# A change to a kernel

A Trainium2 kernel in raw Bass. Each change is traced through the code before it is run; then its result is given, and at the end why.

## The inputs

From the reference program:

~~~python
D_MODEL = 1024
BATCH = 1
SEQ = 512
DEPTH = 2
PLE_DIM = 256
MLA_HEADS = 8
MLA_NOPE = 64
MLA_ROPE = 32
MLA_V = 64
MLA_QK = MLA_NOPE + MLA_ROPE
MLA_Q_LORA = 384
MLA_KV_LORA = 128
ROPE_THETA = 10000.0
Q_BLOCK = 128
FNET_GROUPS = 4
GQA_Q_HEADS = 8
GQA_KV_HEADS = 2
GQA_GROUP = GQA_Q_HEADS // GQA_KV_HEADS
GQA_HEAD_DIM = 64
WINDOW = 128
WIN_BLOCK = 128
FFN_DIM = -(-8 * D_MODEL // (3 * 256)) * 256
RMS_EPS = 1e-6
IN_SPLITS = (MLA_Q_LORA, MLA_KV_LORA, MLA_ROPE,
             GQA_Q_HEADS * GQA_HEAD_DIM, GQA_KV_HEADS * GQA_HEAD_DIM, GQA_KV_HEADS * GQA_HEAD_DIM,
             D_MODEL, D_MODEL, D_MODEL)
IN_COLS = sum(IN_SPLITS)
HEAD_DIM = 64
A_HEADS = 8
B_HEADS = 4
DILATED_CONFIGS = ((128, 1), (512, 4), (2048, 16))
MAX_WINDOW = 2048
A_WIDTH = A_HEADS * HEAD_DIM
B_QK_WIDTH = B_HEADS * 2 * HEAD_DIM
B_V_WIDTH = B_HEADS * 2 * HEAD_DIM
ATTN_IN = 3 * A_WIDTH + 2 * B_QK_WIDTH + B_V_WIDTH
ATTN_OUT = A_WIDTH + B_V_WIDTH
LRU_WIDTH = D_MODEL
def setup_inputs(seed=0):
    out = dict(first_inputs(seed))
    for name, value in second_inputs(seed + 1).items():
        if name != "x":
            out[name + "_2"] = value
    return out
def setup_inputs(seed=0):
    import zlib
    import numpy as np
    out = dict(_drawn_inputs(seed))
    spreads = {}
    factors = {'mla_q_norm': 4.023,
     'gqa_sink': 5.316,
     'attn_norm_2': 6.695,
     'a_q_norm_2': 8.0,
     'a_k_norm_2': 8.0,
     'b_q_norm_2': 8.0,
     'b_k_norm_2': 8.0,
     'b_sub_norm_2': 8.0,
     'b_lam_q1_2': 7.848,
     'b_lam_k1_2': 8.0,
     'rec_norm_2': 8.0,
     'rec_conv_b_2': 5.307,
     'rec_gate_a_b_2': 58.297,
     'rec_gate_x_b_2': 56.971,
     'ffn_norm_2': 5.825,
     'ffn_conv_b_2': 8.0}
    for name, (base, spread) in spreads.items():
        noise = np.random.default_rng([zlib.crc32(name.encode()), seed]).standard_normal(out[name].shape)
        drawn = base * np.exp(spread * noise) if base else spread * noise
        out[name] = __import__('jax').numpy.asarray(drawn.astype(out[name].dtype))
    for name, factor in factors.items():
        out[name] = (out[name] * factor).astype(out[name].dtype)
    return out
~~~

## The kernel

This version passes the check below. Parts that the changes do not touch are left out, as marked.

~~~python
from contextlib import ExitStack
import numpy as np
import concourse.bass as bass
from concourse import mybir
P = 128
SEQ = 512
ST = SEQ // P
DM = 1024
DT = DM // P
LAYERS = 2
FFN1 = 2816
FT1 = FFN1 // P
# ... lines 13 to 46 left out
CHUNK_STEPS = 16
STEPS_QKV = 6 * CHUNK_STEPS
def by_step(*firsts):
    return {step: n for n, step in enumerate(firsts)}
QK_TURNED = {23: (0, 1), 24: (2, 3), 39: (4, 5), 41: (6, 7), 71: (8, 9), 72: (10, 11), 87: (12, 13), 89: (14, 15)}
SCORED = by_step(25, 28, 30, 33, 35, 38, 40, 43, 45, 48, 50, 53, 55, 58, 60, 63, 74, 76, 78, 81, 83, 86, 88, 91, 93, 95)
MAP_TURNED = {33: 0, 35: 1, 38: 2, 40: 3, 43: 4, 45: 5, 48: 6, 50: 7, 53: 8, 55: 9, 58: 10, 60: 11, 63: 12, 65: 13, 68: 14, 70: 15, 81: 16, 83: 17, 86: 18, 88: 19, 91: 20, 93: 21, 95: 22}
MULTIPLIED = {53: (0, 1, 2, 3), 55: (4, 5), 58: (6, 7), 60: (8, 9), 63: (10, 11), 65: (12,), 68: (13,), 70: (14,), 72: (15,)}
HEAD_DONE = by_step(53, 58, 63, 72)
SUMMED, SPREAD = by_step(57, 62, 67, 76), by_step(61, 66, 71, 79)
BIAS_MADE = {48: 0, 50: 1, 66: 2, 68: 3, 84: 4, 85: 5, 93: 6, 94: 7}
ALONE = 26
MULTIPLIED_ALONE = {26: (16, 17), 27: (18, 19), 29: (20, 21), 30: (22, 23), 31: (24, 25), 32: (26, 27), 34: (28, 29), 35: (30, 31)}
PAIR_DONE = {27: 0, 30: 1, 32: 2, 35: 3}
SLOTS = 4
SPLIT_BY_DVE = (11, 12, 14, 15)
BLOCKS = 8
# ... lines 64 to 69 stand in the diff
I32 = mybir.dt.int32
ALU = mybir.AluOpType
ACT = mybir.ActivationFunctionType
AXX = mybir.AxisListType.X
def column_plan():
    at, n = {}, 0
    names = []
    for l in range(LAYERS):
        names += [(f"norm_mix_pre{l}", DT), (f"mla_q_norm{l}", QT), (f"mla_kv_norm{l}", 1),
                  (f"norm_mix_post{l}", DT), (f"norm_ffn_pre{l}", DT), (f"norm_ffn_post{l}", DT),
                  (f"norm_ple{l}", DT), (f"gqa_sink{l}", GQA_H), (f"ffn_norm_2{l}", DT)]
        names += [(f"ffn_conv_w_2{l}_{k}", 2 * FT2) for k in range(3)] + [(f"ffn_conv_b_2{l}", 2 * FT2)]
    names += [("attn_norm_20", DT), ("a_q_norm_20", 1), ("a_k_norm_20", 1), ("b_q_norm_20", 1),
              ("b_k_norm_20", 1), ("b_sub_norm_20", 1), ("rec_norm_20", DT)]
    names += [(f"rec_conv_w_20_{k}", DT) for k in range(4)]
    names += [(f"{v}0", DT) for v in ("rec_conv_b_2", "rec_gate_a_b_2", "rec_gate_x_b_2", "rec_a_param_2")]
    for name, tiles in names:
# ... lines 87 to 152 left out
class Stage:
    def __init__(self, kind, reps, units, tiles, per, *, u0, t0, base, rb=None, width=0, where=None, src=None, dst=None,
                 gain=None, n=0, stat=False, y=None, gy=None, t=0, made=None, kt=0, first=False, last=False, op=0, mode=None,
                 heads=0, comps=1, out=None, l=0, proj=None, rope=None, qk=None, att=None, res=None, norm=None, taps=0, ahead=None, put_off=False, last_square=None):
# ... lines 157 to 161 left out
        self.first, self.last, self.op, self.mode, self.heads, self.comps = first, last, op, mode, heads, comps
        self.out, self.l, self.proj, self.rope, self.qk, self.att = out, l, proj, rope, qk, att
# ... lines 164 to 166 left out
        self.rows, self.second, self.last_square = None, None, last_square
# ... lines 168 to 185 left out
def plan():
# ... lines 187 to 189 left out
        st = Stage(kind, reps, units, tiles, dict(per), u0=at[0], t0=at[1], base=dict(count), **opt)
# ... lines 191 to 196 left out
    def norm(rb, width, where="now", ahead=None, last=None):
# ... lines 198 to 202 left out
        if last is not None:
            per |= {"others_summed": 1, "others_ready": 1}
        return add("norm", per=per, rb=rb, width=width, where=where, ahead=None if ahead is None else early(ahead), last_square=last)
# ... lines 206 to 220 left out
    def branch(kt, src, first, last, op=None, norms=(), reps=4, t=0):
        op, per = need(kt) if op is None else op, {"gate_ready": 2} | ({} if first else {"product_ready": 2})
# ... lines 223 to 225 left out
    def out_y(src, kt, y, op=None):
        n, op = -(-kt // BLOCKS), need(kt) if op is None else op
# ... lines 228 to 236 left out
    def attention(mode, groups, out, **opt):
# ... lines 238 to 242 left out
        per |= {"gqa": {"scores_read": n, "bias_ready": n, "sinks_negated": 1}, "mla": {"max_ready": n, "scores_hi_ready": 2 * n // ST, "scores_lo_ready": 2 * n // ST}}[mode]
        host.att = add("carried", per=per, mode=mode, heads=groups, out=out, **opt)
# ... lines 245 to 256 left out
    for l in range(LAYERS):
# ... lines 258 to 269 left out
        attention("gqa", GQA_H // 2, "OC", l=l, proj=pr, made=fb)
# ... lines 271 to 282 left out
        bm.att.qk, heads.att = heads, bm.att
# ... lines 284 to 314 left out
    v.att = banded()
# ... lines 316 to 338 left out
def build(nc, wall, wnyq, xin, pin, posi, posc, cols, consts, gmask, dft, dftc, dil, lamv, out_):
    with ExitStack() as ctx:
        KB = 1024
        base = [RING]
        def place(name, shape, dt=F32, at=None):
            size = int(np.prod(shape[1:])) * 4
            if at is None:
                at = base[0]
                base[0] += -(-size // 32) * 32
            assert at + size <= nc.sbuf_usable_end, name
            return nc.alloc_sbuf_tensor_at(name, shape, dt, offset=at)
        def sem(name):
            return ctx.enter_context(nc.semaphore(name))
        MX, NM = place("MX", [P, 8]), place("NM", [P, 8])
        X = place("X", [P, DT, SEQ])
        h_at = base[0]
        HH, HL = place("HH", [P, DT, SEQ], F32R), place("HL", [P, DT, SEQ], F32R)
        YH = place("YH", [P, DT, SEQ], at=h_at + 16 * KB)
        w_at = base[0]
        WRAW = place("WRAW", [P, SLOTS, BLOCKS * P])
        WLO = place("WLO", [P, SLOTS, BLOCKS * P], F32R, at=w_at)
        WHI = place("WHI", [P, SLOTS, BLOCKS * P], F32R)
        SG = place("SG", [P, 4, SEQ])
        SQ, TM = place("SQ", [P, 2, SEQ]), place("TM", [P, 2, SEQ])
        ACC = place("ACC", [P, SEQ])
        RBX = place("RBX", [P, SEQ])
# ... lines 365 to 370 stand in the diff
        base[0] += -base[0] % LINE
        o_at = base[0]
        TDH, TDL = place("TDH", [P, 2, FGROUP], F32R), place("TDL", [P, 2, FGROUP], F32R)
        COS, SIN = place("COS", [P, SEQ]), place("SIN", [P, SEQ])
        GD = place("GD", [P, ST, 3 * P])
        s_at = o_at + 18 * KB
        DIL = place("DIL", [P, 3, SEQ], at=o_at)
        U = place("U", [P, 4, SEQ + 4], at=o_at + 6 * KB)
        LAMV = place("LAMV", [P, 4, HD], at=o_at + 17 * KB)
        LS, LT = place("LS", [P, 2], at=o_at + 16 * KB + 64), place("LT", [P, 2], at=o_at + 16 * KB + 96)
        LE = place("LE", [P, 2], at=o_at + 16 * KB + 128)
        SUBG = place("SUBG", [P, 1], at=o_at + 16 * KB + 192)
        GQ = place("GQ", [P, 2], at=o_at + 16 * KB + 160)
        SGX = place("SGX", [P, 2, SEQ], at=o_at + 14 * KB)
        WNRAW = place("WNRAW", [P, DM], at=o_at + 14 * KB)
        LR = place("LR", [P, 6, DT], at=o_at + 16 * KB + 256)
        base[0] = nc.sbuf_usable_end
        def work(name, shape, at, dt=F32):
            return place(name, shape, dt, at=s_at + int(at * KB))
# ... lines 390 to 414 left out
        PLE2 = [work("PLE20", [P, SEQ], 88), work("PLE21", [P, SEQ], 90), work("PLE22", [P, SEQ], 100), place("PLE23", [P, SEQ], at=o_at + 14 * KB)]
        QKV, PT2 = work("QKV", [P, ST, 3 * DM], 0), work("PT2", [P, TURNED // 2, SEQ], 48)
        HQ, SGY = work("HQ", [P, 16, SEQ], 64), work("SGY", [P, 2, SEQ], 96)
        BT2, UB1 = place("BT2", [P, 4, SEQ], at=o_at + 6 * KB), place("UB1", [P, SEQ], at=o_at + 14 * KB)
# ... lines 419 to 431 left out
        ps = [ctx.enter_context(nc.psum_tensor(f"ps{b}", [P, SEQ], F32)) for b in range(8)]
# ... lines 433 to 443 left out
        cst = sem("cst")
        S = {}
# ... lines 446 to 449 left out
        for st in STEPS:
            for name in st.per:
                sig(name)
        def repeat(e, st, body, peel=0):
# ... lines 454 to 466 left out
        def spans(mode, t):
            if mode == "gqa":
# ... lines 469 to 492 left out
        def probs_at(st, q, c=None):
            k = q % ring(st)
            A, s = (SG, 2 * k) if k < 2 else ((SGY, TM)[k - 2] if st.mode == "banded" else SGX, 0)
            return A[:, s:s + 2, :] if c is None else A[:, s + c, :]
        def carried(st):
            return st.kind == "carried"
        def turned_at(st, n):
            if carried(st):
                return {"gqa": PTG, "mla": PT}[st.mode][:, n % 4, :]
# ... lines 502 to 518 left out
        def previous_turn():
            order, before = ([], []), {}
            for m in range(CHUNK_STEPS, STEPS_QKV):
# ... lines 522 to 528 left out
                if m in SUMMED:
                    order[0].append(("sum", SUMMED[m]))
# ... lines 531 to 569 left out
        def qk_chunk(m):
            c = m // CHUNK_STEPS
            return QK_CHUNKS.index(c) if c in QK_CHUNKS else None
# ... lines 573 to 582 left out
        def first_of(st):
            return st.made is not None and st.made.kind == "init"
# ... lines 585 to 594 left out
        def _(sp):
            for h, u in ((None, 0), (0, None), (1, None), (2, None), (None, 1), (3, None), (4, None), (None, 2), (None, 3)):
                if u is None:
# ... lines 598 to 615 left out
        def _(pe):
            def weights(u):
                if isinstance(u, int) and u == 0:
                    pe.wait_ge(first_lo, 1)
                else:
                    pe.wait_ge(wt_lo, u)
            def three(out_, w_at, x_hi, x_lo, first, last):
                pe.matmul(out_, WHI[w_at], x_hi, start=first, stop=False)
                pe.matmul(out_, WHI[w_at], x_lo, start=False, stop=False)
                return pe.matmul(out_, WLO[w_at], x_hi, start=False, stop=last)
            def tile(st, j, k, r, src, kt, k0=0, ready=None, start=True, stop=True):
                weights(st.unit(j, r))
                s = st.unit(j) % SLOTS
                if start:
                    pe.wait_ge(bank_free[st.bank(k)], st.use(k, r))
                hi, lo = src
                for i in range(kt):
                    if ready is not None:
                        pe.wait_ge(S["operand_ready"], ready + k0 + i + 1)
# ... lines 635 to 643 stand in the diff
                pe.wait_ge(S["square_added"], st.at("square_added", 0))
                for s in range(ST):
                    mm = pe.matmul(stat_ps[:, s:s + 1], ACC[:, s * P:(s + 1) * P], ONES[:, 0:1], start=True, stop=True)
                if st.last_square is not None:
                    mm.then_inc(S["others_summed"], 1)
                    for s in range(ST):
                        if s == 0:
                            pe.wait_ge(S["square_half_ready"], st.last_square.at("square_half_ready", 1))
                        if s == ST // 2:
                            pe.wait_ge(S["square_ready"], st.last_square.at("square_ready", DT))
                        mm = pe.matmul(turn_ps[0][:, s:s + 1], SQ[:, 1, s * P:(s + 1) * P], ONES[:, 0:1], start=True, stop=True)
                mm.then_inc(S["norm_summed"], 1)
            def norm_spread(st):
                if st.where == "columns":
                    return
                pe.wait_ge(S["factors_ready"], st.at("factors_ready", 1))
                for s in range(ST):
# ... lines 661 to 666 stand in the diff
                for pair_ in range(2):
                    for s in range(ST):
                        k = ROWS + pair_ * ST + s
                        pe.wait_ge(bank_free[st.bank(k)], st.use(k))
                        if pair_ == 0 and s == 0:
                            pe.wait_ge(S["dft_lo_ready"], st.made.at("dft_lo_ready", 1))
                        at = slice(s * P, (s + 1) * P)
                        for g in range(2):
                            o = ps[st.bank(k)][:, g * FGROUP:(g + 1) * FGROUP]
                            for c in range(2):
                                t = 4 * pair_ + 2 * g + c
                                if s == 0:
                                    pe.wait_ge(S["operand_ready"], st.op + t + 1)
                                pe.matmul(o, HH[:, t, at], TDH[:, c, :], start=c == 0, stop=False)
                                pe.matmul(o, HH[:, t, at], TDL[:, c, :], start=False, stop=False)
                                mm = pe.matmul(o, HL[:, t, at], TDH[:, c, :], start=False, stop=c == 1)
# ... lines 683 to 748 left out
            def cq_sums(st, att):
# ... lines 750 to 752 left out
                for x, at in ((ACC[:, :], 0), (SQ[:, 0, :], ST)):
                    for s in range(ST):
                        mm = pe.matmul(ps[4][:, at + s:at + s + 1], x[:, s * P:(s + 1) * P], ONES[:, 0:1], start=True, stop=True)
                mm.then_inc(S["cq_summed"], 1)
            def cq_spread(st):
                pe.wait_ge(S["cq_factors_ready"], st.at("cq_factors_ready", 1))
                for bank, at in ((5, 0), (4, ST)):
                    for s in range(ST):
                        mm = pe.transpose(ps[bank][:, s * P:(s + 1) * P], RC["Q"][:, at + s:at + s + 1].to_broadcast([P, P]), IDENT[:, :])
# ... lines 762 to 773 left out
            def proj(st):
                if st.made is None:
# ... lines 776 to 822 left out
            def score_operands(st, g, c, t):
                a, b = spans(st.mode, t)
                at, ks, rows = slice(t * P, (t + 1) * P), slice(a * P, b * P), half(c)
                if st.mode == "gqa":
# ... lines 827 to 829 left out
            def values(st, g, c, kt):
                if differential(st, g):
                    return QKV[:, kt, CHUNK_VB * SEQ + g * P:CHUNK_VB * SEQ + (g + 1) * P]
                if st.mode == "gqa":
# ... lines 834 to 838 left out
            def attention_ready(st):
                pe.wait_ge(S["factor_rows_ready"], st.at("factor_rows_ready", 0))
                if st.mode == "gqa":
# ... lines 842 to 981 left out
            def opening_slow(st):
# ... lines 983 to 998 left out
                        mm = part(st, 2, 2, pair["H"], i - LAG, i == LAG, i == DT + LAG - 1)
                mm.then_inc(unit_used, 1)
                if st.norm is not None:
                    norm_sum(st.norm)
                opened(st, 3)
                for i in range(DT):
                    if i == DT // 2 and st.norm is not None:
                        norm_spread(st.norm)
                    mm = part(st, 3, 3, pair["H"], i, i == 0, i == DT - 1)
                mm.then_inc(unit_used, 1)
            def opening_first(st):
                for i in range(DT + 5):
                    for j in range(3):
                        t = i - 2 * j
                        if t == 0:
                            opened(st, j)
# ... lines 1015 to 1020 stand in the diff
                            if t == DT:
                                mm.then_inc(unit_used, 1)
                norm_sum(st.norm)
                opened(st, 3)
                for i in range(DT):
                    if i == DT // 2:
                        norm_spread(st.norm)
                    mm = part(st, 3, 3, pair["H"], i, i == 0, i == DT - 1)
                mm.then_inc(unit_used, 1)
            def opening_fast(st):
                for j in range(2):
                    opened(st, j)
                for i in range(DT):
                    pe.wait_ge(S["operand_ready"], st.op + i + 1)
                    if i == DT // 2:
                        norm_sum(st.norm)
# ... lines 1037 to 1052 left out
            def qkv(st):
                att = st.att
                opening_rows(st)
                for m in range(CHUNK_STEPS, STEPS_QKV):
# ... lines 1057 to 1064 left out
                    if m in SUMMED:
                        out_sums(att, SUMMED[m])
# ... lines 1067 to 1170 left out
            def out_sums(st, h):
                turn_free(st, ("sum", h))
                pe.wait_ge(S["out_square_ready"], st.at("out_square_ready", h + 1))
                for s in range(ST):
                    mm = pe.matmul(ps[6][:, s:s + 1], ACC[:, s * P:(s + 1) * P], ONES[:, 0:1], start=True, stop=True)
                mm.then_inc(S["out_squares_summed"], 1)
            def out_spread(st, h):
                turn_free(st, ("spread", h))
                pe.wait_ge(S["out_factors_ready"], st.at("out_factors_ready", h + 1))
                for s in range(ST):
                    mm = pe.transpose(ps[6][:, s * P:(s + 1) * P], RC["Y"][:, h * ST + s:h * ST + s + 1].to_broadcast([P, P]), IDENT[:, :])
# ... lines 1182 to 1202 left out
            def recurrent(st):
                def gates(j, k0, n0):
                    weights(st.unit(j))
                    sl = st.unit(j) % SLOTS
                    for m in range(4):
                        pe.wait_ge(S["operand_ready"], st.at("operand_ready", n0 + m + 1))
                        for g in range(2):
                            k = k0 + 2 * m + g
                            pe.wait_ge(bank_free[st.bank(k)], st.use(k))
                            c = (g * 4 + m) * P
                            three(ps[st.bank(k)][:, :], (slice(None), sl, slice(c, c + P)), XRH[:, n0 + m, :], XRL[:, n0 + m, :],
                                  True, True).then_inc(S["part_multiplied"] if 2 * m + g < 7 else unit_used, 1)
                opening_fast(st)
                tile(st, 4, 4, 0, pair["H"], DT)
                gates(5, 5, 0)
                for j in range(6, 11):
                    tile(st, j, j + 7, 0, pair["H"], DT)
                gates(11, 18, 4)
# ... lines 1221 to 1231 left out
        def _(act):
            def split_early(n):
                s = n % SLOTS
                act.wait_ge(raw[s], 16 * (n // SLOTS + 1))
                act.activation(WHI[:, s, :], WRAW[:, s, :], ACT.Copy).then_inc(wt_hi, 1)
            def split_of(st, j, r=0):
# ... lines 1238 to 1241 left out
                if isinstance(r, int) and n + r * st.units in FOLDS:
                    f = FOLDS[n + r * st.units]
                    act.wait_ge(S["weights_folded"], 2 * f + 2)
                    act.activation(WHI[:, s, :], WF[:, f % FOLDED, :], ACT.Copy).then_inc(wt_hi, 1)
                    return
                act.wait_ge(raw[s], 16 * (n // SLOTS + 1) + r * (16 * (st.units // SLOTS)) if st.units % SLOTS == 0
                            else 16 * (n // SLOTS + 1))
                act.activation(WHI[:, s, :], WRAW[:, s, :], ACT.Copy).then_inc(wt_hi, 1)
            def square(st, src, i, r=0, done="square_ready", slot=None):
                if st.at("square_added", i - 1) > 0:
                    act.wait_ge(S["square_added"], st.at("square_added", i - 1, r))
                act.activation(SQ[:, i % 2 if slot is None else slot, :], src, ACT.Square)\
                   .then_inc(S[done] if isinstance(done, str) else done, 1)
            def init(st):
                act.dma_start(CONST[:, :], consts).then_inc(const_in, 16)
                act.dma_start(COLS[:, 0:DT], cols[:, 0:DT]).then_inc(gain_in, 16)
# ... lines 1258 to 1263 stand in the diff
                act.activation(TDH[:, :, :], TDRAW[:, :, :], ACT.Copy).then_inc(S["dft_hi_ready"], 1)
            def angles(st):
                act.wait_ge(S["table_stepped"], st.at("table_stepped", 3))
                for t in range(ST):
                    a, b = spans("gqa", t)
                    act.activation(GD[:, t, 0:(b - a) * P], POSF[:, a * P:b * P], ACT.Abs, bias=POSC[:, t:t + 1])\
                       .then_inc(S["table_looked_up"], 1)
                act.wait_ge(S["table_stepped"], st.at("table_stepped", 11))
                act.activation(SIN[:, :], ANG[:, :], ACT.Sin).then_inc(S["table_looked_up"], 1)
                act.activation(TURN[:, :], ANG[:, :], ACT.Abs).then_inc(S["table_looked_up"], 1)
            def cosines(st):
                act.wait_ge(S["table_stepped"], st.at("table_stepped", 12))
                act.activation(COS[0:MLA_QK, :], TURN[0:MLA_QK, :], ACT.Sin).then_inc(S["table_looked_up"], 1)
                act.activation(COS[MLA_QK:P, :], ANG[MLA_QK:P, :], ACT.Sin).then_inc(S["table_looked_up"], 1)
            def kept(st, i):
                act.wait_ge(S["operand_ready"], st.at("operand_ready", i + 1))
                if st.stat:
                    square(st, update_ps[i % 3][:, :], i)
                act.activation(X[:, i, :], update_ps[i % 3][:, :], ACT.Copy).then_inc(S["residual_kept"], 1)
            def operand(st):
                src, (hi, lo) = source[st.src], pair[st.dst]
                if st.made is not None and st.made.kind == "proj":
                    for k in range(4):
                        act.wait_ge(bank_free[st.made.bank(k)], st.made.use(k) + 1)
                for i in range(st.n):
# ... lines 1289 to 1296 left out
                    act.activation(hi[:, t, :], x, ACT.Copy, **scale).then_inc(S["operand_hi_ready"], 1)
# ... lines 1298 to 1301 left out
                    if i == 0 and st.late_copy is not None:
# ... lines 1303 to 1311 left out
            def norm(st):
                if st.ahead is not None:
# ... lines 1314 to 1317 left out
                act.activation(RB[st.rb][:, :], stat_ps[:, :], ACT.Copy).then_inc(S["factor_rows_ready"], 1)
            def fourier(st):
# ... lines 1320 to 1324 left out
                for k in range(2 * ST):
# ... lines 1326 to 1329 left out
                    act.activation(PG[:, 1, s, 2 * pair_:2 * pair_ + 2, :], ps[st.bank(k)][:, :].rearrange("p (g n) -> p g n", g=2),
                                   ACT.Copy, scale=RC["X"][:, s:s + 1]).then_inc(bank_free[st.bank(k)], 1)
                act.wait_ge(S["nyquist_loaded"], st.at("nyquist_loaded", 48))
                act.activation(WN[:, :], WNRAW[:, :], ACT.Copy).then_inc(S["nyquist_hi_ready"], 1)
                for i in range(2 * FGROUPS):
                    k = COLS_EVEN + i
                    act.wait_ge(S["tokens_transformed"], st.at("tokens_transformed", i + 1))
                    act.activation(by_frequency(OBH[:, i, :]), by_parity(ps[st.bank(k)][:, 0:UH]), ACT.Copy).then_inc(S["operand_hi_ready"], 1)
                k = NYQUIST
                act.wait_ge(S["tokens_transformed"], st.at("tokens_transformed", 9))
                for at in (0, 64):
                    act.activation(by_frequency(NY[at:at + FGROUPS, :]), by_parity(ps[st.bank(k)][0:FGROUPS, 0:UH]), ACT.Copy)\
                       .then_inc(S["nyquist_hi_ready"], 1)
            def fourier_branch(st):
                att = st.att
                for q in range(att.heads * ST + DEPTH + 1):
# ... lines 1346 to 1357 left out
                    elif n < DT:
# ... lines 1359 to 1361 left out
                            act.wait_ge(bank_free[st.bank(k - 7)], st.use(k - 7) + 1)
                        act.activation(TM[:, n % 2, 0:UH], ps[st.bank(k)][:, 0:UH], ACT.Copy, scale=0.5).then_inc(bank_free[st.bank(k)], 1)
                heads_hi(att, unit_used, st.unit(2 * DT - 1) + 1)
                act.wait_ge(wt_lo, FOLD_UNITS[DT * st.l + DT - 1])
                for k, bank in ((0, 5), (1, 4)):
                    act.wait_ge(S["cq_spread"], st.cq.at("cq_spread", k + 1))
                    act.activation((RBQ, RBK)[k][:, :], ps[bank][:, :], ACT.Copy).then_inc(S["cq_rows_ready"], 1)
            def cq_square(st, i):
                act.wait_ge(bank_free[st.proj.bank(i)], st.proj.use(i) + 1)
                act.wait_ge(S["factor_rows_ready"], st.at("factor_rows_ready", 0))
                if i == QT:
                    act.wait_ge(S["cq_square_added"], st.at("cq_square_added", 1))
                dst = ACC[:, :] if i == 0 else SQ[:, (i - 1) % 2, :]
                act.activation(dst, CQ[:, i, :], ACT.Square).then_inc(S["cq_square_ready"], 1)
            def heads_hi(att, done, at):
                act.wait_ge(done, at)
                for g in range(att.heads):
# ... lines 1379 to 1384 stand in the diff
            def branch_mla(st):
                att = st.att
                for q in range(att.heads * ST + DEPTH + 1):
                    r, part_ = divmod(q, 3)
                    if q < att.heads * ST:
                        if 4 + q < 2 * MLA_H:
                            score_hi(att, 4 + q)
                        exponentials(att, q)
                    if DEPTH <= q < att.heads * ST + DEPTH:
                        turned_copies(att, q - DEPTH)
                    if r >= DT - 2:
                        continue
                    if part_ == 0:
                        split_of(st, 2 * r)
                    if part_ == 1:
                        act.wait_ge(bank_free[st.bank(2 * r)], st.use(2 * r) + 1)
                        act.activation(GT[:, :], GT[:, :], ACT.Tanh, scale=0.5).then_inc(S["gate_ready"], 1)
# ... lines 1402 to 1404 left out
            def branch(st):
                def body(r):
                    for j in range(4):
                        if j % 2 == 0:
                            act.wait_ge(bank_free[st.bank(j)], st.use(j, r) + 1)
                            act.activation(SG[:, j // 2, :], SG[:, j // 2, :], ACT.Sigmoid).then_inc(S["gate_ready"], 1)
                        elif st.last:
                            act.wait_ge(S["product_ready"], st.at("product_ready", 1 + j // 2, r))
                            act.activation(tile_of(r * 2 + j // 2, MGH), tile_of(r * 2 + j // 2, MG), ACT.Copy)\
# ... lines 1414 to 1416 left out
            def proj(st):
                for j in range(11):
                    act.wait_ge(unit_used, st.unit(j))
                    split_of(st, j)
                    if st.tables is not None:
# ... lines 1422 to 1428 left out
                act.activation(VR[:, :, :], ps[st.bank(11)][:, :].rearrange("p (a c) -> p a c", a=ST), ACT.Copy)\
                   .then_inc(bank_free[st.bank(11)], 1)
            def score_hi(st, n):
# ... lines 1432 to 1440 left out
                hi, _, x = score_halves(n)
                act.activation(hi, x, ACT.Copy).then_inc(S["scores_hi_ready"], 1)
            def mla_heads(st):
# ... lines 1444 to 1449 left out
                for t in range(ST):
# ... lines 1451 to 1460 left out
                    act.activation(VA[:, t, :], ps[st.bank(k)][:, :], ACT.Copy, scale=RC["Q"][:, ST + t:ST + t + 1])\
                       .then_inc(bank_free[st.bank(k)], 1)
            def rope(st):
                act.wait_ge(S["rope_keys_doubled"], st.at("rope_keys_doubled", 1))
                src = KRAW[MLA_NOPE:P, :].rearrange("p (o s) -> p o s", o=1).to_broadcast([P - MLA_NOPE, MLA_H, SEQ])
                act.activation(KA[MLA_NOPE:P, :, :], src, ACT.Copy).then_inc(S["rope_keys_spread"], 1)
            def exponentials(st, q):
# ... lines 1468 to 1474 left out
                for c in range(2):
                    p = probs_at(st, q, c)
                    x, w_, scale = {"mla": (score_bank(st, q, c), w, MLA_QK ** -0.5), "gqa": (p, w + 1, 1.0)}.get(mode, (p, w, 1.0))
# ... lines 1478 to 1482 left out
            def turned_copy(st, q, c):
# ... lines 1484 to 1489 left out
                act.activation(turned_at(st, n)[:, 0:(b - a) * P], turn_bank(st, n)[:, 0:(b - a) * P], ACT.Copy).then_inc(S["turned_copied"], 1)
            def out_y(st):
                n = st.units // 4
                def body(r):
                    if st.rows is not None and r == 1:
                        ple_in(st.rows)
                    for j in range(st.units):
                        k = j // n
                        act.wait_ge(unit_used, st.unit(j if j % n == n - 1 else j - 1, r) + 1)
                        if j % n == n - 1:
                            act.wait_ge(S["square_added"], st.at("square_added", k - 1, r))
                            act.activation(SQ[:, k % 2, :], ps[st.bank(k)][:, :], ACT.Square).then_inc(S["square_ready"], 1)
                            act.activation(tile_of(r * 4 + k, source[st.y]), ps[st.bank(k)][:, :], ACT.Copy).then_inc(bank_free[st.bank(k)], 1)
                        split_of(st, j, r)
                repeat(act, st, body, 1)
            def residual(st):
                n = st.units // 4
                def body(r):
                    for j in range(st.units):
                        k = j // n
                        if j % n == n - 1 and st.gain:
# ... lines 1511 to 1513 left out
                            act.activation(tile_of(t, HH), tile_of(t, X), ACT.Copy, scale=col(st.gain, t)).then_inc(S["operand_hi_ready"], 1)
# ... lines 1515 to 1518 left out
                        if j % n == n - 1 and STEPS[-1].made is st:
# ... lines 1520 to 1522 left out
            def swiglu(st):
                def body(r):
# ... lines 1525 to 1527 left out
                    for j in range(4):
# ... lines 1529 to 1531 left out
                        else:
                            act.wait_ge(S["product_ready"], st.at("product_ready", 1 + j // 2, r))
                            act.activation(tile_of(r * 2 + j // 2, F1H), TM[:, j // 2, :], ACT.Copy).then_inc(S["operand_hi_ready"], 1)
# ... lines 1535 to 1540 left out
            def ple_in(st):
                act.wait_ge(S["ple_loaded"], st.made.at("ple_loaded", 16))
                for t in range(2):
                    act.activation(POH[:, t, :], PT_IN[:, t, :], ACT.Copy).then_inc(S["operand_hi_ready"], 1)
# ... lines 1545 to 1548 left out
            def ple_copy(st, m):
# ... lines 1550 to 1553 left out
                act.activation(ple_at(st.t + m), ps[st.bank(m)][:, :], ACT.Copy).then_inc(bank_free[st.bank(m)], 1)
            def ple(st):
                def gate(n):
# ... lines 1557 to 1563 left out
                    act.activation(SG[:, n % 4, :], ps[st.bank(n)][:, :], ACT.Sigmoid).then_inc(bank_free[st.bank(n)], 1)
                    split_of(st, n)
                    product_square(n)
                def last_gate(n):
                    early_, late = slice(0, SEQ // 2), slice(SEQ // 2, SEQ)
                    act.activation(SG[:, n % 4, early_], ps[st.bank(n)][:, early_], ACT.Sigmoid).then_inc(S["gate_half_ready"], 1)
                    act.activation(SG[:, n % 4, late], ps[st.bank(n)][:, late], ACT.Sigmoid).then_inc(bank_free[st.bank(n)], 1)
# ... lines 1571 to 1588 left out
            def qkv(st):
# ... lines 1590 to 1593 left out
                for m in range(CHUNK_STEPS - ST + 1, STEPS_QKV + 1):
# ... lines 1595 to 1602 left out
                    if j % 4 == 3 and qk_chunk(m - 2) is not None:
                        act.wait_ge(bank_free[st.bank(j - 3 + s)], st.use(j - 3 + s) + 1)
                        head_square(att, qk_chunk(m - 2), s)
# ... lines 1606 to 1613 left out
                for k in range(ALONE, 32 + 4):
# ... lines 1615 to 1620 left out
                    if k in PAIR_DONE:
                        g = DIFF_H + PAIR_DONE[k]
                        act.wait_ge(S["pair_multiplied"], att.at("pair_multiplied", 4 * g + 4))
                        act.activation(O2H[:, out_tile(g), :], out_bank(att, g)[:, :], ACT.Copy).then_inc(S["operand_hi_ready"], 1)
            def rows_copy(st, c, s):
# ... lines 1626 to 1630 left out
                act.activation(QKV[:, s, c * SEQ:(c + 1) * SEQ], ps[st.bank(k)][:, :], ACT.Copy, scale=RC["X"][:, s:s + 1]).then_inc(bank_free[st.bank(k)], 1)
# ... lines 1632 to 1636 left out
            def placed_copy(st, i):
                f = QK_TILES[i]
                act.wait_ge(S["qk_turned"], st.at("qk_turned", i + 1))
                act.activation(HQ[:, placed_at(f), :], tile_bank(i)[:, :], ACT.Copy, scale=GQ[:, f // 8:f // 8 + 1]).then_inc(S["qk_placed"], 1)
# ... lines 1641 to 1645 left out
            def out_hi(st, h):
                act.wait_ge(S["out_scaled"], st.at("out_scaled", h + 1))
                act.activation(O2H[:, out_tile(h), :], UB[h % 2][:, :], ACT.Copy).then_inc(S["operand_hi_ready"], 1)
# ... lines 1649 to 1651 left out
            def conv_ffn(st):
                def body(r):
                    for j in range(4):
# ... lines 1655 to 1660 left out
                        else:
                            act.wait_ge(S["product_ready"], st.at("product_ready", 1 + j // 2, r))
                            act.activation(tile_of(r * 2 + j // 2, F2H), SG[:, j, :], ACT.Copy).then_inc(S["operand_hi_ready"], 1)
                repeat(act, st, body, 1)
            def recurrent(st):
# ... lines 1666 to 1670 left out
                def conv_hi(t):
                    act.wait_ge(S["conv_tap_added"], st.at("conv_tap_added", 3 * t + 3))
                    act.activation(XRH[:, t, :], XR[:, t, :], ACT.Copy).then_inc(S["operand_hi_ready"], 1)
                def gates(j, k0, n0, ms=range(4)):
                    for m in ms:
                        for g in range(2):
                            k = k0 + 2 * m + g
                            if 2 * m + g < 7:
                                act.wait_ge(S["part_multiplied"], st.at("part_multiplied", n0 // 4 * 7 + 2 * m + g + 1))
                            else:
                                act.wait_ge(unit_used, st.unit(j) + 1)
                            act.activation((RT, IT)[g][:, n0 + m, :], ps[st.bank(k)][:, :], ACT.Tanh, scale=0.5,
                                           bias=LR[:, 4 + g, n0 + m:n0 + m + 1]).then_inc(bank_free[st.bank(k)], 1)
# ... lines 1684 to 1703 left out
                def out_hi(n):
                    act.wait_ge(S["product_ready"], st.at("product_ready", n + 1))
                    act.activation(ROH[:, n, :], gate_at(n), ACT.Copy).then_inc(S["operand_hi_ready"], 1)
# ... lines 1707 to 1712 left out
                act.wait_ge(S["decay_stepped"], st.at("decay_stepped", 0))
                gates(5, 5, 0)
                split_of(st, 5)
                decay(0)
                decay(1)
                conv_begun(4)
                decay(2)
                conv_hi(4)
                split_of(st, 6)
                conv_begun(5)
                decay(3)
                conv_hi(5)
                split_of(st, 7)
                conv_begun(6)
                conv_hi(6)
                split_of(st, 8)
# ... lines 1729 to 1736 stand in the diff
                decay(4)
                split_of(st, 12)
                decay(5)
                decay(6)
                split_of(st, 13)
                decay(7)
                roots(4)
                split_of(st, 14)
                gelu(0)
                for n in range(1, DT):
                    gelu(n)
                    if n == 1:
                        split_of(st, 15)
                    out_hi(n - 1)
                    if n in (3, 5):
                        split_of(st, 16 + n // 5)
# ... lines 1753 to 1763 left out
        def _(dve):
            def init(st):
                dve.memset(ONES[:, :], 1.0).then_inc(cst, 1)
                dve.memset(NEGH[:, :], -0.5).then_inc(cst, 1)
                dve.memset(MX[:, :], 0.0).then_inc(cst, 1)
# ... lines 1769 to 1795 left out
            def cosines(st):
                dve.wait_ge(S["table_looked_up"], st.at("table_looked_up", ST + 2))
                dve.tensor_scalar(TURN[:, :], TURN[:, :], -1.0, float(np.float32(np.pi / 2)), ALU.mult, ALU.add).then_inc(S["table_stepped"], 1)
                for t in range(ST):
                    a, b = spans("gqa", t)
# ... lines 1801 to 1834 left out
            def norm(st):
                if st.last_square is not None:
# ... lines 1837 to 1852 left out
            def remainder(st, dst, src, k, r, gain=None):
                hi, lo = dst
                dve.wait_ge(S["operand_hi_ready"], st.at("operand_hi_ready", k, r))
                if gain is None:
# ... lines 1857 to 1972 left out
            def scaled(st, k, r, dst, src=None, rb=None, const=None):
                src = ps[st.bank(k)][:, :] if src is None else src
                rb = RBX[:, :] if rb is None else rb
                if const is None:
# ... lines 1977 to 1996 left out
            def proj(st):
# ... lines 1998 to 2001 left out
                for k in range(len(dst)):
                    fold_of(st, k)
                    if st.tables is not None:
# ... lines 2005 to 2064 left out
            def scores_read(st, q):
# ... lines 2066 to 2069 left out
                for c in range(2):
                    n = 2 * q + c
                    m = MX[:, s + c:s + c + 1]
# ... lines 2073 to 2076 left out
                    if mode == "gqa":
# ... lines 2078 to 2086 left out
                nm, m2 = NM[:, s:s + 2], MX[:, s:s + 2]
                if mode == "gqa":
# ... lines 2089 to 2119 left out
            def out_y(st):
                n = st.units // 4
                def body(r):
                    if st.rows is not None and r == 1:
# ... lines 2124 to 2216 left out
            def qkv(st):
                att = st.att
                weights_lo(st, 2)
                for m in range(CHUNK_STEPS - 1, STEPS_QKV):
# ... lines 2221 to 2224 left out
                    if m in SUMMED:
                        out_mean(att, SUMMED[m])
# ... lines 2227 to 2236 left out
                    if j % 4 == 3 and qk_chunk(m - 3) is not None:
                        head_sum(att, qk_chunk(m - 3), s)
                    j, s = divmod(m - 6, ST)
                    if j % 4 == 3 and qk_chunk(m - 6) is not None:
                        normed(att, qk_chunk(m - 6), s)
# ... lines 2242 to 2272 left out
            def normed(st, c, s):
                dve.wait_ge(S["qk_factors_ready"], st.at("qk_factors_ready", 2 * c + s // 2 + 1))
                v = normed_at(4 * c, s, 4).rearrange("p (a c) -> p a c", c=HD)
                f = FQ[:, head_sums(4 * c, s)].rearrange("p (a o) -> p a o", o=1).to_broadcast([P, 8, HD])
# ... lines 2277 to 2306 left out
            def conv_ffn(st):
                dve.wait_ge(S["factor_rows_ready"], st.at("factor_rows_ready", 0))
                dve.wait_ge(S["zeros_set"], st.at("zeros_set", 0))
                def body(r):
                    for j in range(4):
# ... lines 2312 to 2315 left out
                        conv(st, j, r, conv_ps[j][:, :], lambda m: col(f"ffn_conv_w_2{st.l}_{m}", c), 3)
# ... lines 2317 to 2322 left out
            def recurrent(st):
# ... lines 2324 to 2336 left out
                def gate_in(n):
                    j, k = ((4, 4), (10, 17), (12, 26), (13, 27), (14, 28), (15, 29), (16, 30), (17, 31))[n]
                    dve.wait_ge(unit_used, st.unit(j) + 1)
                    if n > 5:
                        dve.wait_ge(S["operand_ready"], st.at("operand_ready", DT + n - 3))
                    scaled(st, k, 0, gate_at(n))
# ... lines 2343 to 2349 left out
                    dve.scalar_tensor_tensor(RT[:, n, :], SQ[:, n % 2, :], 1.0, RT[:, n, :], ALU.add, ALU.mult).then_inc(S["decay_rest_ready"], 1)
                def scan(n):
                    dve.wait_ge(S["root_ready"], st.at("root_ready", n + 1))
                    dve.wait_ge(S["gated_input_ready"], st.at("gated_input_ready", n + 1))
                    dve.tensor_tensor(IT[:, n, :], IT[:, n, :], RT[:, n, :], ALU.mult).then_inc(S["scan_input_ready"], 1)
                    dve.wait_ge(S["scan_input_ready"], st.at("scan_input_ready", n + 1))
                    dve.tensor_tensor_scan(RT[:, n, :], DECAY[:, n, :], IT[:, n, :], 0.0, ALU.mult, ALU.add).then_inc(S["scan_done"], 1)
                def product(n):
                    dve.wait_ge(S["scan_done"], st.at("scan_done", n + 1))
                    dve.wait_ge(S["gate_ready"], st.at("gate_ready", n + 1))
                    dve.tensor_tensor(gate_at(n), gate_at(n), RT[:, n, :], ALU.mult).then_inc(S["product_ready"], 1)
                def out_lo(n):
                    remainder(st, (ROH[:, n, :], ROL[:, n, :]), gate_at(n), DT + n + 1, 0)
                dve.wait_ge(S["factor_rows_ready"], st.at("factor_rows_ready", 0))
                dve.wait_ge(S["zeros_set"], st.at("zeros_set", 0))
                for t in range(4):
                    channel(t)
# ... lines 2367 to 2374 stand in the diff
                channel(4)
                rest(1)
                conv_of(4)
                rest(2)
                channel(5)
                conv_lo(4)
                conv_of(5)
                rest(3)
                channel(6)
                conv_lo(5)
                conv_of(6)
# ... lines 2386 to 2393 stand in the diff
                for k in range(4, DT):
                    gated(k)
                rest(4)
                weights_lo(st, 12)
                rest(5)
                gate_in(2)
                rest(6)
                rest(7)
                gate_in(3)
                for k in range(4, DT):
                    scan(k)
                    if k == 5:
                        weights_lo(st, 14)
                weights_lo(st, 15)
                gate_in(4)
                for k in range(DT):
                    if 3 < k < DT - 1:
                        gate_in(k + 1)
# ... lines 2412 to 2423 left out
        def _(pool):
# ... lines 2425 to 2435 left out
            def init(st):
                pool.wait_ge(cst, 3)
# ... lines 2438 to 2468 left out
            def norm(st):
# ... lines 2470 to 2475 left out
                if st.ahead is not None:
                    remainder_early(st.ahead)
            def bias_tile(st, h, t):
                slope = -float(np.float32(2.0 ** (-8.0 * (h + 1) / GQA_H)))
                w = (spans("gqa", t)[1] - spans("gqa", t)[0]) * P
# ... lines 2481 to 2525 left out
                    if q < st.units:
                        remainder_of(st, q)
                pool.wait_ge(S["cq_mean_ready"], st.cq.at("cq_mean_ready", 2))
                pool.tensor_tensor(RC["Q"][:, 0:2 * ST], VAR[:, 0:2 * ST], NEGH[:, 0:2 * ST], ALU.pow).then_inc(S["cq_factors_ready"], 1)
            def branch_mla(st):
                att = st.att
                for q in range(att.heads * ST + DEPTH + 1):
                    r, part_ = divmod(q, 3)
                    if 1 <= q <= att.heads * ST:
                        probs_scaled(att, q - 1)
                    if r < DT - 2 and part_ != 1:
                        remainder_of(st, 2 * r + part_ // 2)
            def qkv(st):
                att = st.att
                for h in range(DIFF_H):
                    bias_of(att, DIL_H + h)
# ... lines 2542 to 2553 stand in the diff
                        remainder_early(att.ahead)
                    probs_scaled(att, k)
            def head_factors(st, c, half_):
                pool.wait_ge(S["qk_means_ready"], st.at("qk_means_ready", 2 * c + half_ + 1))
                at = head_sums(4 * c, 2 * half_, 2)
                pool.tensor_tensor(FQ[:, at], VQ[:, at], NEGH[:, :], ALU.pow).then_inc(S["qk_factors_ready"], 1)
            def out_factors(st, h):
                pool.wait_ge(S["out_mean_ready"], st.at("out_mean_ready", h + 1))
                at = slice(h * ST, (h + 1) * ST)
                pool.tensor_tensor(RC["Y"][:, at], VAR[:, at], NEGH[:, 0:ST], ALU.pow).then_inc(S["out_factors_ready"], 1)
            does = dict(init=init, fourier=fourier, operand=operand, norm=norm, qkv=qkv, fourier_branch=fourier_branch, branch_mla=branch_mla)
            for st in STEPS:
                if st.kind in does:
                    does[st.kind](st)
                elif st.units:
                    units(st)
def packed_weights(inputs):
# ... lines 2571 to 2594 left out
def packed_columns(inputs):
    cols = np.zeros((P, N_COLS), np.float32)
    for name, c in COL.items():
        tap = None
        if name.count("conv_w"):
            name, tap = name.rsplit("_", 1)
        a = inputs[name[:-1]][int(name[-1])]
        if tap is not None:
# ... lines 2603 to 2655 left out
~~~

## The check

Each version is built for the chip and then run in the instruction-level simulator with its race detector on. The run must end, and the outputs must be finite and agree with the reference within bounds. A version can fail by a data race, a semaphore race, a deadlock, NaN or inf, wrong values, a read of memory that it has not written, or a refusal by the build. The simulator fills memory that was never written with NaN and refuses most reads of bytes that still belong to an earlier tile.

## Change 1, to the kernel above

~~~diff
--- before.py
+++ after.py
@@ -64,6 +64,8 @@
 AHEAD = 3
 BANKS = 4
 LAG = 3
+WARM = 7
+UNREAD = 0
 LINE = 128
 F32 = mybir.dt.float32
 F32R = mybir.dt.float32r
@@ -365,6 +367,7 @@
         CONST, ONES = place("CONST", [P, P + MLA_QK + 1]), place("ONES", [P, 1])
         IDENT, ROT, INVF = CONST[:, 0:P], CONST[:, P:P + MLA_QK], CONST[:, P + MLA_QK:P + MLA_QK + 1]
         NEGH, VAR = place("NEGH", [P, 16]), place("VAR", [P, 16])
+        SIGT = place("SIGT", [P, 1])
         COLS = place("COLS", [P, N_COLS])
         RC = {k: place(f"RC{k}", [P, 16]) for k in "XYQK"}
         SM, RS, NS = (place(n, [P, 8]) for n in ("SM", "RS", "NS"))
@@ -635,9 +638,16 @@
                     mm = three(ps[st.bank(k)][:, :], (slice(None), s, slice(i * P, i * P + P)), hi[:, k0 + i, :],
                                lo[:, k0 + i, :], start and i == 0, stop and i == kt - 1)
                 mm.then_inc(unit_used, 1)
+            def keep_busy(bank, n):
+                for _ in range(n):
+                    pe.matmul(ps[bank][:, :], ONES[:, 0:1].to_broadcast([P, P]), ONES[:, 0:1].to_broadcast([P, SEQ]), start=True, stop=True)
             def norm(st):
                 norm_sum(st)
+                if st.last_square is not None:
+                    keep_busy(UNREAD, 1)
                 norm_spread(st)
+                if st.last_square is not None:
+                    keep_busy(UNREAD, 2)
             def norm_sum(st):
                 if st.at("factor_rows_ready", 0) > 0:
                     pe.wait_ge(S["factor_rows_ready"], st.at("factor_rows_ready", 0))
@@ -661,6 +671,8 @@
                     mm = pe.transpose(stat_ps[:, s * P:(s + 1) * P], RC[st.rb][:, s:s + 1].to_broadcast([P, P]), IDENT[:, :])
                 mm.then_inc(S["factors_spread"], 1)
             def init(st):
+                pe.wait_ge(cst, 1)
+                keep_busy(3, WARM)
                 pe.wait_ge(const_in, 16)
                 pe.wait_ge(cst, 3)
             def fourier(st):
@@ -1015,6 +1027,8 @@
                         if 0 <= t < DT:
                             pe.wait_ge(S["operand_hi_ready"], st.op_hi + t + 1)
                             high(st, j, t)
+                        if j == 0 and 1 <= i <= 3:
+                            keep_busy(3, 1)
                         if 1 <= t <= DT:
                             pe.wait_ge(S["operand_ready"], st.op + t)
                             mm = low(st, j, t - 1)
@@ -1258,6 +1272,7 @@
                 act.dma_start(COLS[:, DT:N_COLS], cols[:, DT:N_COLS]).then_inc(ld, 16)
                 act.wait_ge(cst, 3)
                 act.activation(MX[:, :], MX[:, :], ACT.Copy)
+                act.activation(SIGT[:, :], MX[:, 0:1], ACT.Copy)
                 act.wait_ge(gain_in, 16)
             def turns(st):
                 act.wait_ge(turn_in, 16 * TURN_LOADS)
@@ -1379,6 +1394,8 @@
                     if g < att.heads - 1:
                         act.wait_ge(bank_free[att.made.heads_bank()], att.made.heads_use(g) + 1)
                     else:
+                        if att.mode == "gqa":
+                            act.activation(SIGT[:, :], SIGT[:, :], ACT.Sigmoid)
                         act.wait_ge(S["pair_multiplied"], att.at("pair_multiplied", 4 * g + 4))
                     x = raw_heads(att, g) if g < att.heads - 1 else out_bank(att, g)[:, :]
                     act.activation(pair[att.out][0][:, g, :], x, ACT.Copy).then_inc(S["operand_hi_ready"], 1)
@@ -1729,8 +1746,9 @@
                 conv_begun(7)
                 roots(0)
                 conv_hi(7)
+                gates(11, 18, 4, range(1))
                 split_of(st, 9)
-                gates(11, 18, 4, range(2))
+                gates(11, 18, 4, range(1, 2))
                 split_of(st, 10)
                 gates(11, 18, 4, range(2, 4))
                 split_of(st, 11)
@@ -2367,8 +2385,8 @@
                     if t:
                         conv_lo(t - 1)
                     conv_of(t)
+                gate_in(0)
                 conv_lo(3)
-                gate_in(0)
                 for k in range(4):
                     gated(k)
                 rest(0)
@@ -2386,8 +2404,8 @@
                 channel(7)
                 conv_lo(6)
                 conv_of(7)
+                gate_in(1)
                 conv_lo(7)
-                gate_in(1)
                 for k in range(4):
                     scan(k)
                 weights_lo(st, 11)
@@ -2542,12 +2560,12 @@
                 for m in range(CHUNK_STEPS - 1, STEPS_QKV):
                     if m - 2 in SCORED:
                         probs_scaled(att, SCORED[m - 2])
+                    if m % 2 == 0 and m % CHUNK_STEPS < 4 and qk_chunk(m - CHUNK_STEPS) is not None:
+                        head_factors(att, qk_chunk(m - CHUNK_STEPS), m % CHUNK_STEPS // 2)
+                    if m in SUMMED:
+                        out_factors(att, SUMMED[m])
                     if m in BIAS_MADE:
                         bias_of(att, BIAS_MADE[m])
-                    if m in SUMMED:
-                        out_factors(att, SUMMED[m])
-                    if m % 2 == 0 and m % CHUNK_STEPS < 4 and qk_chunk(m - CHUNK_STEPS) is not None:
-                        head_factors(att, qk_chunk(m - CHUNK_STEPS), m % CHUNK_STEPS // 2)
                 for k in range(ALONE - 1, 32):
                     if k == 30:
                         pool.wait_ge(wt_lo, att.ahead - 1)
~~~

### Trace

**Step 1. The hunks in order.**
- Constants `WARM = 7` and `UNREAD = 0`.
- `SIGT`, a `[P, 1]` F32 tensor between `VAR` and `COLS`. It takes 32 bytes per partition.
- PE: `keep_busy(bank, n)` issues fp32 matmuls from `ONES` into `ps[bank]` with no increment. `norm` calls it on bank 0, once after the sums and twice after the spread, where `last_square` is set.
- PE `init`: `wait_ge(cst, 1)` and seven matmuls into bank 3.
- PE `opening_first`: one matmul into bank 3 for i = 1, 2, 3.
- ACT `init`: a copy from `MX[:, 0:1]` to `SIGT`.
- ACT `heads_hi`: an in-place Sigmoid of `SIGT` before the last pair's wait in gqa mode.
- ACT `recurrent`: gates m = 0 of unit 11 move before `split_of(st, 9)`.
- DVE `recurrent`: `gate_in(0)` moves before `conv_lo(3)`, and `gate_in(1)` before `conv_lo(7)`.
- Pool `qkv`: head factors and output factors move before the bias tile.

**Step 2. Is the `keep_busy` matmul legal?** The stationary operand is `ONES[:, 0:1]` broadcast to [128, 128]. The moving operand is the same column broadcast to [128, 512]. The output is 512 fp32 values, which is 2 KiB and exactly one bank. Both operands are F32 in SBUF with step 0 in the free dimension only. Passing code already gives `pe.transpose` a `to_broadcast([P, P])` operand and gives matmul `ONES[:, 0:1]`. `start=True` overwrites, so no stale PSUM enters. The operand is legal.

**Step 3. Who writes `ONES` first?** `dve.memset(ONES[:, :], 1.0).then_inc(cst, 1)` is the first of three increments of `cst`, all on DVE. DVE is strict FIFO, so value 1 can only be the `ONES` memset. `wait_ge(cst, 1)` therefore covers both the bytes and the semaphore question.

**Step 4. Bank 3 in `init` and `opening_first`.** For j = 0, t = i, so the inserts at i = 1, 2, 3 fall between `high(st, 0, i)` and `low(st, 0, i - 1)`. The open groups then are j = 0 from i = 0 and j = 1 from i = 2; j = 2 opens at i = 4. Could `first_mm` on bank 3 clear their bits? The zero region is one bank, and with `BANKS = 4` the early tiles appear to sit in banks 0, 1 and 2. Tile 3 starts after `norm_sum` through `opened(st, 3)` and overwrites bank 3 on the same in-order engine. The bank mapping is left out, but nothing printed reads bank 3 this early.

**Step 5. Bank 0 in `norm`.** Before the first insert PE has passed `wait_ge(S["square_ready"], st.last_square.at("square_ready", DT))`. That increment comes from ACT's last square, behind the gate Sigmoids in ACT's FIFO, so ACT's reads of the gate banks are done. Would the insert destroy the partial sums in `turn_ps[0]`? `out_sums` calls `turn_free` and writes `ps[6]`, which points to bank 6 for that name; its definition is left out. `stat_ps` is also undefined in print. No printed line puts either in bank 0, so no fault is shown here.

**Step 6. ACT `init`.** The lines are now:
- `act.wait_ge(cst, 3)`
- `act.activation(MX[:, :], MX[:, :], ACT.Copy)`
- `act.activation(SIGT[:, :], MX[:, 0:1], ACT.Copy)`
- `act.wait_ge(gain_in, 16)`

The first activation writes all 8 columns of `MX`, and the second reads column 0. What orders that read after that write? The first activation has no `then_inc`, and no wait stands between the two. `cst` reaching 3 covers only DVE's memset, which is the earlier write. `gain_in` comes after the read and is a DMA's count.

Does queue order suffice? The Trainium skill's VectorE page says a same-engine read-after-write is not made safe by issue order. It reports stale reads on VectorE, and also for a ScalarE accumulator output used by the next op's scale. It adds that the vendor's compiler wants a semaphore for such an edge. ScalarE's strict FIFO gives a start order, not visibility of the bytes.

The kernel follows this rule in its own code. In `scan`, DVE increments `scan_input_ready` on writing `IT` and then waits for it before its own `tensor_tensor_scan` reads `IT`. In `product`, DVE waits for its own `scan_done`. Those self-waits would be needless if one queue ordered a write and a following read. The new pair has neither increment nor wait, so the access is unordered on every schedule. The values are zero before and after, so the numbers would not show it; a race detector works from ordering, not values.

**Step 7. The Sigmoid of `SIGT`.** Its bytes come from the `init` copy. Many ACT waits on PE counts that follow from later ACT increments lie between, such as `unit_used` after `operand_hi_ready`. The next layer's Sigmoid lies equally far away. Its result is never used and 0 gives 0.5, so it stays finite. This access is ordered.

**Step 8. ACT unit 11, m = 0.** ACT waits `part_multiplied` at 7 + 1 and 7 + 2. PE needs unit 11's weights, `operand_ready` at 5 (from `conv_lo(4)`), and free banks. `split_of(st, 9)` frees nothing for unit 11, since its slot serves a later unit. Both `range(1)` and `range(1, 2)` keep the k numbering, giving k = 18, 19 and then 20, 21. No cycle appears.

**Step 9. DVE moves.** `gate_in(0)` waits for unit 4, which PE issues before `gates(5, 5, 0)`, the first user of `conv_lo(3)`'s operand. `gate_in(1)` waits for unit 10, ahead of `gates(11, 18, 4)`, whose m = 3 alone needs `conv_lo(7)`. Neither wait depends on the displaced call. `gate_at`'s layout is left out.

**Step 10. Pool order.** `BIAS_MADE` shares no m with `SUMMED` (57, 62, 67, 76). Of the steps in `BIAS_MADE`, only 66 has both head factors and a bias tile. For m = 66, DVE's `head_sum` covers m − 3 = 62 and 63 by its steps 65 and 66, so half 1's means are due by then. Nothing printed makes them need bias 2, made at 66. Each semaphore keeps its own order.

**Step 11. Weighing.** The PE fillers, the ACT split and the DVE and Pool moves close as far as printed. What remains is the `MX` write followed at once by a same-engine read with no semaphore. It stands in the opening instructions and is independent of timing. The expected failure is a data race on `MX` in ACT's `init`. The remaining doubt is whether the detector exempts accesses in one ScalarE queue.

Verdict before the run: it fails with a data race (chance of passing: 36 in 100).

### Result

The version failed with a data race.

~~~text
RaceCondition: Single-core race (core 0)
READ(MX_49) without proper synchronization with prior op WRITE(MX_49) which is Activation instruction #4, but this READ is only synchronized with Activation instructions through #0.
Prior Instruction I-11844 : ACT Activation wait:S[cst]>=3 out=[dt.float32@MX_49_set:[[8, 128], [1, 8]]] in=[dt.float32@MX_49_set:[[8, 128], [1, 8]], 0, 1, 0] func=ActivationFunctionType.Copy 
Current Instruction I-11845 : ACT Activation out=[dt.float32@SIGT_67_set:[[1, 128], [1, 1]]] in=[dt.float32@MX_49_set:[[8, 128], [1, 1]], 0, 1, 0] func=ActivationFunctionType.Copy 
~~~

## Trying a fix

Step 6 of the trace found this fault. I-11844 is the in-place copy of `MX` after `cst` >= 3, and I-11845 is the new `SIGT` copy that reads column 0 of `MX_49`. A repair needs a source that ACT has not just written; `ONES` is one.

~~~diff
--- before.py
+++ after.py
@@ -1273,5 +1273,5 @@
                 act.wait_ge(cst, 3)
                 act.activation(MX[:, :], MX[:, :], ACT.Copy)
-                act.activation(SIGT[:, :], MX[:, 0:1], ACT.Copy)
+                act.activation(SIGT[:, :], ONES[:, 0:1], ACT.Copy)
                 act.wait_ge(gain_in, 16)
             def turns(st):
~~~

`ONES` is written once in the printed code, by DVE's first `cst` increment, and ACT has already waited for 3. The two ACT copies now share no bytes, and no count or address changes. `SIGT` starts at 1, and its repeated Sigmoid stays finite and unused. The remaining risk is a fault hidden so far, in the later Sigmoid's ordering or in the fillers of banks 0 and 3, whose mapping is left out. Chance of passing: 82 in 100.

The patched version passed the check.

The run confirms the cause: with `ONES[:, 0:1]` as the source, the race is gone and no second fault shows (not run on a chip). The patch cures the fault and gives up no part of the change; only `SIGT`'s starting value becomes 1. "A repair needs a source that ACT has not just written" is too strong: an increment on the `MX` copy and an ACT wait for it would also order the read. No hunk was tested alone.

## Why change 1 failed

The deciding rule is that, off TensorE, program order on one engine does not order a read after a write; the message shows it for ACT, and the Trainium skill's VectorE page measures such stale reads. Before the change, no printed ACT line read `MX` directly behind that copy.

The page measured this kind of hazard on trn2, though not for a plain ScalarE tensor read. Here a stale read would return the memset's 0.0, the same value that the copy writes, and no printed line uses `SIGT` beyond its own Sigmoid. So only the checker objects to this instance (not run on a chip).

The trace in hindsight. Step 6 decided it.

The result settles the doubt left in step 11: the detector does not exempt two accesses in one ScalarE queue. Steps 4, 5, 8 and 9 rested partly on left-out lines, such as the bank mapping, `stat_ps`, `turn_ps`, the slot that `split_of(st, 9)` serves and `gate_at`. The patched version keeps those edits and passed, so the simulator found no fault in them; that settles nothing about the chip. Step 7's ordering was also tested: the patched version still writes `SIGT` in `init` and reads it in the later Sigmoid, and the detector raised nothing there. The value that step 7 gives, 0, holds for the failing version; the patched one starts from 1.

To carry over. When an instruction is added right behind another on the same ScalarE queue, check whether it reads what that one writes. If so, look for an increment on the write and a wait before the read, even for a dummy operand whose value does not matter.
